# A change to a kernel

A Trainium2 kernel in raw Bass. Each change is traced through the code before it is run; then its result is given, and at the end why.

## The inputs

From the reference program:

~~~python
D_MODEL = 1024
BATCH = 1
SEQ = 1024
DEPTH = 1
CHUNK = 64
D_MIX = D_MODEL
RET_WIDTH = D_MIX // 2
RET_HEADS = 4
RET_DK = RET_WIDTH // RET_HEADS
RET_DV = RET_WIDTH // RET_HEADS
ROPE_BASE = 10000.0
GLA_WIDTH = D_MIX - RET_WIDTH
GLA_HEADS = 4
GLA_KEY_WIDTH = GLA_WIDTH // 2
GLA_DK = GLA_KEY_WIDTH // GLA_HEADS
GLA_DV = GLA_WIDTH // GLA_HEADS
GLA_GATE_RANK = 16
GLA_GATE_TAU = 16.0
D_FF = 4 * D_MODEL
LN_EPS = 1e-5
DEEPNORM_ALPHA = (2.0 * DEPTH) ** 0.25
DEEPNORM_BETA = (8.0 * DEPTH) ** -0.25
IN_SPLITS = (RET_WIDTH, RET_WIDTH, RET_WIDTH, RET_WIDTH,
             GLA_KEY_WIDTH, GLA_KEY_WIDTH, GLA_WIDTH, GLA_WIDTH, GLA_GATE_RANK)
D_IN_PROJ = sum(IN_SPLITS)
VALUE_SLOTS = (2, 6)
_first_inputs = first_inputs
_narrow_inputs = first_inputs
MEM_LEN = 256
D_MIX_2 = D_MODEL
SSD_WIDTH = D_MIX_2 // 2
SSD_HEAD_DIM = 64
SSD_HEADS = SSD_WIDTH // SSD_HEAD_DIM
SSD_GROUPS = 2
SSD_HEADS_PER_GROUP = SSD_HEADS // SSD_GROUPS
SSD_STATE = 128
SSD_CONV = 4
def setup_inputs(seed=0):
    out = dict(first_inputs(seed))
    for name, value in second_inputs(seed + 1).items():
        if name != "x":
            out[name + "_2"] = value
    return out
def setup_inputs(seed=0):
    import zlib
    import numpy as np
    out = dict(_drawn_inputs(seed))
    spreads = {}
    factors = {}
    for name, (base, spread) in spreads.items():
        noise = np.random.default_rng([zlib.crc32(name.encode()), seed]).standard_normal(out[name].shape)
        drawn = base * np.exp(spread * noise) if base else spread * noise
        out[name] = jnp.asarray(drawn.astype(out[name].dtype))
    for name, factor in factors.items():
        out[name] = (out[name] * factor).astype(out[name].dtype)
    return out
~~~

## The kernel

This version passes the check below. Parts that the changes do not touch are left out, as marked.

~~~python
from contextlib import ExitStack
import numpy as np
import concourse.bass as bass
from concourse import mybir
P = 128
SEQ = 1024
D = 1024
TT = SEQ // P
KT = D // P
HALF = 512
CHUNK = 64
EPS = 1e-5
# ... lines 13 to 39 left out
for _pr in range(2):
    MIX1[f"gg{_pr}"] = [(3072 + _pr * 256, 256)]
# ... lines 42 to 45 left out
MIX2.update(dt=[(1536, 8)], s5rg=[(1544, 512)], rgg=[(2056, 256)])
def chunk_places(chunks):
    places, at = {}, 0
    for name, pieces in chunks.items():
# ... lines 50 to 76 left out
        ret[:, 0, h] = np.exp(lg[h] * np.abs(m - n)) * seen * P ** -0.5
        ret[:, 1, h] = (np.exp(lg[h] * (n + 1.0)) * P ** -0.5) * np.ones((P, 1))
    k_decay = np.exp(lg[None, :] * (P - 1.0 - i)[:, None]).astype(f)
    same = (m // CHUNK) == (n // CHUNK)
    gla = np.empty((P, 2, 2, P), f)
    gla[:, :, 0] = (same & (m <= n))[:, None]
    gla[:, :, 1] = (same & (m > n))[:, None]
    base = np.concatenate([np.eye(P), m <= n, m > n, np.ones((P, P))], axis=1).astype(f)
    iota1 = np.ones((P, 1), f) * (np.arange(SEQ, dtype=f))[None, :]
    return {"k_rope": rope, "k_ret": ret, "k_gla": gla, "k_base": base, "k_decay": k_decay, "k_iota": iota1,
            "block_decay": [float(np.exp(lg[h] * P)) for h in range(4)]}
def program(nc, I, out, block_decay):
    ctx = ExitStack()
    with ctx:
        def sb(name, shape, dt=F32):
            return ctx.enter_context(nc.sbuf_tensor(name, shape, dt))
        def sem(name):
            return ctx.enter_context(nc.semaphore(name))
        R = sb("R", [P, TT, D])
        XT = sb("XT", [P, 2, KT, SEQ], F16)
        Hf = sb("Hf", [P, 8192])
        H = Hf[:, :].bitcast(F16).rearrange("p (l k n) -> p l k n", l=2, k=KT)
        WS = sb("WS", [P, 2, 2048])
        WB = sb("WB", [P, 2, 2, 4096], F16)
        S = sb("S", [P, 15, 1024])
        BASE = sb("BASE", [P, 4, P])
        COL = sb("COL", [P, NCOLS])
        ST = sb("ST", [P, 8, 12])
        MV = sb("MV", [P, 8, 2])
        SD = sb("SD", [P, 3, 8])
        MODC = sb("MODC", [P, 4, 8])
        SM = sb("SM", [P, 88])
        PS = ctx.enter_context(nc.psum_tensor("PS", [P, 8, 512], F32))
        IDENT, LE, GT, ONES = (BASE[:, i, :] for i in range(4))
        TMP = S[:, 13:15, :].rearrange("p a n -> p (a n)").rearrange("p (q n) -> p q n", n=HALF)
        def col(name, i=0, n=1):
            at = COLS[name][0] + i
            return COL[:, at:at + n]
        w_loaded = [sem("w_loaded0"), sem("w_loaded1")]
        w_stage_free = sem("w_stage_free")
        w_hi = sem("w_hi")
        w_split = sem("w_split")
        w_used = sem("w_used")
        job_done = sem("job_done")
        side_done = sem("side_done")
        evac = [sem(f"evac{b}") for b in range(8)]
        tmp_full = sem("tmp_full")
        piece_done = sem("piece_done")
        var_ready = sem("var_ready")
        sd_ready = sem("sd_ready")
# ... lines 127 to 133 stand in the diff
        late_in = [sem("late_in0"), sem("late_in1")]
        late_used = sem("late_used")
        gate_b_in = sem("gate_b_in")
        silu_c = sem("silu_c")
        modc_ready = sem("modc_ready")
        par_in = {n: sem(f"par_{n}") for n in ("ret", "gla", "ln1", "ln2", "rg", "s5", "iota", "ln1_2", "ln2_2", "ln3_2")}
        rows_ready = sem("rows_ready")
        mix_a = sem("mix_a")
        mix_v = sem("mix_v")
        stored = sem("stored")
        w_out, w_ff1, w_ff2 = (I[k][0] for k in ("w_out", "w_ff1", "w_ff2"))
        w_out2, w1_2, w2_2 = (I[k][0] for k in ("w_out_2", "mlp_w1_2", "mlp_w2_2"))
        w_ada = I["w_ada"].rearrange("p (c j n) -> p c j n", c=12, j=8)
        def by_k(w):
            return w.rearrange("(k p) n -> p k n", p=P)
        NF = 4096 // HALF
        def wide(c, n=HALF):
            return WB[:, c % 2, :, 0:8 * n].rearrange("p l (k n) -> p l k n", k=8)
        def deep(c):
            return WB[:, c % 2, :, :].rearrange("p l (k n) -> p l k n", k=4)
        def rank_pair(hf, l):
            return WB[:, 0, 0, hf * 128:(hf + 1) * 128].rearrange("p (k l n) -> p k l n", k=4, l=2)[:, :, l, :]
        names = ["glr"] + [f"ret{h}" for h in range(4)]
        for pr in range(2):
            names += [f"gg{pr}", f"gla{pr}"]
        names += ["out0", "out1"]
        C = {n: i for i, n in enumerate(names)}
        C["mlp1"] = len(names)
        C["end1"] = C["mlp1"] + 2 * NF
        names2 = ["z", "ssd0", "dt", "wk0", "wk1", "ssd1", "wv0", "wv1", "s5rg", "rgg", "o2_0", "o2_1",
                  "wq0", "wq1", "wo0", "wo1"]
        for i, n in enumerate(names2):
            C[n] = C["end1"] + i
        C["mlp2"] = C["end1"] + len(names2)
        N_CHUNKS = C["mlp2"] + 2 * NF
        N_ENGINES = 3
        def unit(mem, i, n=1):
            return mem[:, i:i + n, :].rearrange("p a n -> p (a n)")
        RU = {n: unit(S, i) for n, i in dict(qr=0, kr=1, qh=2, kh=3, sw=4, cos=5, sin=6, v=7, g0=10).items()}
        RU.update({n: unit(R, i) for n, i in dict(qd=0, kn=1, a=2, rs=3, on=4, g1=5).items()})
# ... lines 174 to 181 stand in the diff
        ret_units, gla_units = RU, GU
        def ret_wide(h):
            return 6 + 9 * h
        def gla_wide(pr):
            return 47 + 15 * pr
        LATE_JOBS = (4, 16, 25, 34, 43, 55, 56, 57)
        ADA = [Hf[:, q * 2048:(q + 1) * 2048] for q in range(4)]
        ADA += [XT[:, :, :, :].rearrange("p l k n -> p (l k n)").bitcast(F32)[:, q * 2048:(q + 1) * 2048]
                for q in (1, 3)] + [unit(S, 0, 2), unit(S, 2, 2)]
        ADA_CHUNK = (0, 2, 1, 3)
        QUADS = [(0, 0), (0, 1), (4, 0), (4, 1)]
        LATE = [Hf[:, 2048:4096], Hf[:, 6144:8192]]
        GATE_ROWS = {0: (9, 0), 1: (9, 1), 6: (12, 0), 7: (12, 1)}
        def mod_columns(chunk):
            v = {0: 0, 1: 1, 3: 2, 4: 3}[chunk // 2]
            return MODC[:, v, 4 * (chunk % 2):4 * (chunk % 2) + 4], col("b_mod", 8 * v + 4 * (chunk % 2), 4)
        def ret_side(h, what, g):
            return 16 + 10 * h + {"sc": 0, "kt": 2, "u": 4, "o": 6, "mt": 8}[what] + g
        def gla_side(pr):
            return 56 + 24 * pr
        WIDE = {"out": 70}
        SIDE = {"out": 104, "mlp1": 120}
        PIECES = {"mlp1": 128, "o2": 156, "wo": 188}
        def mv_ret(h, what):
            return 3 * h + {"rot": 1, "states": 2, "gated": 3}[what]
        def mv_gla(pr, what):
            return 12 + 4 * pr + {"sums": 1, "scaled": 2, "states": 3, "gated": 4}[what]
        def ma_gla(pr, i):
            return 2 * pr + i + 1
        def ret_v_jobs(h):
            return range(ret_wide(h) + 5, ret_wide(h) + 9)
        def ret_qk_jobs(h):
            at = ret_wide(h)
            return (at + 1 if h == 0 else at, at + 2, at + 3, at + 4)
        def need_wide(eng, j):
            eng.wait_ge(evac[j % 4], j // 4 + 1)
        def need_wide_all(eng, jobs):
            for j in jobs:
                need_wide(eng, j)
        def need_side(eng, k):
            eng.wait_ge(evac[4 + k % 4], k // 4 + 1)
        def need_side_done(eng, k):
            eng.wait_ge(side_done, k + 1)
        XU = XT[:, :, :, :].rearrange("p l k n -> p (l k n)").bitcast(F32).rearrange("p (a n) -> p a n", a=8)
        YZ = unit(S, 0, 4).rearrange("p (t n) -> p t n", t=TT)
        SSD_T = [S[:, 4 + f, :] for f in range(4)]
        XDT = unit(S, 4, 2).rearrange("p (t n) -> p t n", t=TT)
        XN = unit(S, 8, 2).rearrange("p (t n) -> p t n", t=TT)
        BN = S[:, 10, :]
        RAW = [S[:, 11, :], S[:, 12, :]]
        WT = [S[:, 11, i * HALF:(i + 1) * HALF] for i in range(2)]
# ... lines 233 to 246 left out
        KTC = unit(S, 4, 2).rearrange("p (k m) -> p k m", k=KT)
# ... lines 248 to 251 left out
        OUT_ORDER = [(n, t) for first in (0, 4) for n in range(2) for t in range(first, first + 4)]
# ... lines 253 to 323 left out
        S5_SETUP = dict(c=S[:, 0:2, :], b=S[:, 2:4, :], step_c=S[:, 4:6, :], fold_c=S[:, 10:12, :], tmp=S[:, 8, :],
# ... lines 325 to 331 left out
        SB5 = dict(cos=[half(S[:, 14, :], 0), Hf[:, 6144:6656]], sin=[half(S[:, 14, :], 1), Hf[:, 6656:7168]],
# ... lines 333 to 336 left out
                   cos_im=S[:, 6, 256:256 + PAIRS + 1], k0=S[:, 6, 0:256], bt=S[:, 4:6, :],
# ... lines 338 to 341 left out
        def _(sp):
            sp.dma_start(BASE[:], I["k_base"].rearrange("p (a n) -> p a n", a=4)).then_inc(consts_in, 16)
            sp.dma_start(COL[:], I["cols"]).then_inc(consts_in, 16)
            for i in range(4):
                sp.dma_start(R[:, 2 * i:2 * i + 2, :], I["x"][0].rearrange("(t p) f -> p t f", p=P)[:, 2 * i:2 * i + 2, :]
# ... lines 347 to 361 left out
            def wide_chunk(c, pieces):
                width = sum(n for _, _, n in pieces)
                for hf in range(2):
                    dst = WS[:, hf, 0:4 * width].rearrange("p (k n) -> p k n", k=4)
                    at, parts = 0, []
                    for src, first, n in pieces:
                        parts.append((dst[:, :, at:at + n], by_k(src)[:, 4 * hf:4 * hf + 4, first:first + n]))
                        at += n
                    stage(c, hf, parts)
            def mix_chunk(name):
                src, (at, n) = (I["w_mix"], MIX1_AT[name]) if name in MIX1 else (I["w_mix_2"], MIX2_AT[name])
# ... lines 373 to 392 left out
            for h in range(4):
                mix_chunk(f"ret{h}")
                if h == 0:
                    for i, at in enumerate((2 * D, 5 * D)):
                        sp.dma_start(S[:, (9, 12)[i], :], I["b_ada"][:, at:at + D].to_broadcast([P, D])
                                     ).then_inc(gate_b_in, 16)
            for pr in range(2):
                mix_chunk(f"gg{pr}")
# ... lines 401 to 408 left out
            for g in range(2):
# ... lines 410 to 412 left out
                for n in range(2):
                    wide_chunk(C[("wk", "wv")[g] + str(n)], [(I[("xa_wk_2", "xa_wv_2")[g]][0], n * HALF, HALF)])
# ... lines 415 to 418 left out
            for n in range(2):
                wide_chunk(C[f"wq{n}"], [(I["xa_wq_2"][0], n * HALF, HALF)])
            for n in range(2):
                wide_chunk(C[f"wo{n}"], [(I["xa_wo_2"][0], n * HALF, HALF)])
# ... lines 423 to 428 left out
        def _(pool):
# ... lines 430 to 456 left out
            def residual(tail, first, rows_at):
                pool.wait_ge(ln_rows, tail + 1)
                need_side_done(pool, SIDE[first] + 15)
                pool.wait_ge(piece_done, PIECES[first])
                for t in range(TT):
                    pool.tensor_tensor(R[:, t, :], R[:, t, :], S[:, rows_at, :], ALU.mult)
                    pool.drain()
                    pool.tensor_tensor(R[:, t, :], R[:, t, :], S[:, rows_at + 1, :], ALU.add)
# ... lines 465 to 489 left out
            for t in range(TT):
                pool.wait_ge(rows_ready, 8 * 6 + t + 1)
                pool.tensor_tensor(R[:, t, :], R[:, t, :], S[:, 0, :], ALU.mult)
                pool.drain()
                pool.tensor_tensor(R[:, t, :], R[:, t, :], S[:, 1, :], ALU.add)
                pool.drain().then_inc(res_ready, 1)
        @block.tensor
        def _(pe):
# ... lines 498 to 513 left out
            def gemm(o, lhs, rhs, n, first=True, last=True):
                for k in range(n):
                    (ah, al), (bh, bl) = lhs(k), rhs(k)
                    pe.matmul(o, ah, bh, start=(first and k == 0), stop=False, skip_group_check=True)
# ... lines 518 to 556 left out
            def quad(q):
                k0, hf = QUADS[q]
                for k in range(k0, k0 + 4):
                    transpose_rows(lambda t: R[:, t, :], 4 * hf, k)
# ... lines 561 to 606 left out
            def gate_job(pr, j):
                W = wide(C[f"gg{pr}"], 256)
# ... lines 609 to 615 left out
            for h in range(-1, 4):
# ... lines 617 to 621 left out
                for j in range(8):
# ... lines 623 to 675 left out
                    if j == 7:
# ... lines 677 to 683 left out
                        for g in range(2):
                            b = side_bank()
                            for u in range(4):
                                n = (4 * g + u) * P
                                mm = pe.transpose(PS[:, b, u * P:(u + 1) * P], RU["on"][:, n:n + P], IDENT)
# ... lines 689 to 694 left out
            for pr in range(2):
# ... lines 696 to 700 left out
                for hf in range(2):
                    b = side_bank()
                    side_end(pe.matmul(PS[:, b, :], GU["gw"][0:32, pr * P:(pr + 1) * P],
# ... lines 704 to 714 left out
                for g in range(2):
                    b = side_bank()
                    for u in range(4):
                        n = (4 * g + u) * P
                        mm = pe.transpose(PS[:, b, u * P:(u + 1) * P], GU["ebl"][:, n:n + P], IDENT)
                    side_end(mm)
                for j in range(TT):
                    b = side_bank()
                    hh, r = j % 2, slice(64 * (j % 2), 64 * (j % 2) + 64)
                    for u in range(2):
                        t = 2 * (j // 2) + u
                        for f, (ks, qs) in enumerate((("e2", "p1"), ("e1", "p2"))):
# ... lines 727 to 733 left out
                for g in range(4):
# ... lines 735 to 738 left out
                    for u in range(4):
                        c = 8 * (g // 2) + 2 * u + g % 2
                        r, t = slice(64 * (c % 2), 64 * (c % 2) + 64), c // 2
# ... lines 742 to 747 left out
                for g in range(4):
# ... lines 749 to 753 left out
                    for u in range(4):
                        t = 4 * (g % 2) + u
                        for hh in (g // 2,):
# ... lines 757 to 761 left out
                            for cc in range(2):
# ... lines 763 to 765 left out
                                r = slice(64 * hh, 64 * hh + 64)
                                mm = pe.matmul(PS[64 * cc:64 * cc + 64, b, at:at + P],
                                               GU["eb"][r, c * 64:c * 64 + 64], GU["st"][r, c, :],
# ... lines 769 to 777 left out
                on3 = GU["on"].rearrange("p (t n) -> p t n", t=TT)
# ... lines 779 to 792 left out
            def out_projection(c0, A, src, ks=range(KT), started=False):
                for n, t in OUT_ORDER:
# ... lines 795 to 797 left out
                    if started and n == 0 and t < 4:
                        gemm(PS[:, J[0] % 4, :], lambda k: hilo(A, 6 + k, t * P, (t + 1) * P),
                             lambda k: hilo(W, 6 + k, 0, HALF), 2, first=False).then_inc(job_done, 1)
# ... lines 801 to 870 left out
            mlp(C["mlp1"], lambda t: R[:, t, :], False, 4)
# ... lines 872 to 1028 left out
            for j in range(9):
                tile = slice(j * P, (j + 1) * P)
                if j == 2:
                    pe.wait_ge(s5_bt_in, 16)
                    b = side_bank()
                    for jj in range(8):
                        t = slice(jj * P, (jj + 1) * P)
# ... lines 1036 to 1046 left out
                if j >= 1:
                    jj = j - 1
                    tile = slice(jj * P, (jj + 1) * P)
                    first, last = jj % 4 == 0, jj % 4 == 3
                    if first:
# ... lines 1052 to 1056 left out
                    pe.matmul(PS[:, odd, :], B["c"][:, 0, tile], h[:, 1:], start=first, stop=False, skip_group_check=True)
                    pe.matmul(PS[:, even, :], B["step_c"][:, 0, tile], h[:, 0:PAIRS], start=first, stop=False,
# ... lines 1059 to 1067 left out
                    if last:
                        f = jj // 4
                        need_side(pe, SIDE["s5"] + 4)
                        mm = pe.matmul(PS[:, even, :], B["k0"][:, f * P:(f + 1) * P], half(S[:, f, :], 0),
# ... lines 1072 to 1085 left out
            out_projection(C["o2_0"], H, lambda t: R[:, t, :], range(4, 8))
# ... lines 1087 to 1156 left out
            out_projection(C["wo0"], H, lambda t: R[:, t, :], started=True)
# ... lines 1158 to 1160 left out
        def _(act):
# ... lines 1162 to 1190 left out
            def normalise(dst, t):
                NT[0] += 1
                act.wait_ge(norm_ready, NT[0])
                act.activation(dst, R[:, t, :], ACT.Identity, scale=SD[:, 2, t:t + 1],
# ... lines 1195 to 1204 left out
            def round_part(c, hf):
                round_half(c % 2, hf, 4 * narrow.get(c, HALF), loaded_at[c], c + 1)
            def round_chunk(c):
                for hf in range(2):
                    round_part(c, hf)
# ... lines 1210 to 1222 left out
            def quad(q):
                k0, hf = QUADS[q]
                act.wait_ge(modc_ready, 1 + q // 2)
                for k in range(k0, k0 + 4):
# ... lines 1227 to 1230 left out
            round_chunk(C["glr"])
            quad(1)
            quad(2)
            act.dma_start(S[:, 11, :].rearrange("p (a h n) -> p a h n", a=2, h=4), I["k_ret"]).then_inc(par_in["ret"], 16)
            act.dma_start(S[:, 5:7, :], I["k_rope"]).then_inc(par_in["ret"], 16)
            quad(3)
            barrier(1)
            round_chunk(C["ret0"])
# ... lines 1239 to 1242 left out
            round_chunk(C["ret1"])
            RU = ret_units
            gg3 = gla_units["gg"].rearrange("p (t n) -> p t n", t=TT)
# ... lines 1246 to 1253 left out
            for h in range(-1, 4):
                nxt = h < 3
                if nxt:
                    if h >= 0:
                        act.wait_ge(mix_v, mv_ret(h, "rot"))
                    for j in range(4):
                        if j == 1 and h >= 0:
                            J[0] += 1
                        b = wide_in()
                        if j == 1 and h >= 0:
                            for g in range(2):
                                K[0] = ret_side(h, "kt", g)
                                if h >= 1 and g == 0:
                                    need_side_done(act, ret_side(h - 1, "u", 1))
                                bb = side_in()
                                act.activation(RU["kn"][:, g * HALF:(g + 1) * HALF], PS[:, bb, :], ACT.Copy,
                                               scale=col("k_decay", h)).then_inc(evac[bb], 1)
                        dst = RU["qr"] if j < 2 else RU["kr"]
                        act.activation(dst[:, (j % 2) * HALF:(j % 2 + 1) * HALF], PS[:, b, :],
                                       ACT.Copy, scale=UNSCALE).then_inc(evac[b], 1)
                else:
                    for g in range(2):
                        K[0] = ret_side(h, "kt", g)
                        if g == 0:
                            need_side_done(act, ret_side(h - 1, "u", 1))
                        bb = side_in()
                        act.activation(RU["kn"][:, g * HALF:(g + 1) * HALF], PS[:, bb, :], ACT.Copy,
                                       scale=col("k_decay", h)).then_inc(evac[bb], 1)
                if not nxt:
                    gates(1)
                    round_chunk(C["gg1"])
                load_late(h + 2)
                for j in range(4):
                    if nxt:
                        b = wide_in()
                        if j == 0 and h >= 0:
                            need_side_done(act, ret_side(h, "o", 1))
                        if j == 0 and h >= 1:
                            act.wait_ge(mix_v, mv_ret(h - 1, "gated"))
                        src = PS[:, b, :].rearrange("p (t n) -> p t n", t=2)
                        act.activation(RU["v"][:, j * 256:(j + 1) * 256].rearrange("p (t n) -> p t n", t=2),
                                       src[:, :, 0:P], ACT.Copy, scale=UNSCALE)
                        act.activation(RU[f"g{(h + 1) % 2}"][:, j * 256:(j + 1) * 256].rearrange(
                            "p (t n) -> p t n", t=2), src[:, :, P:256], ACT.Silu, scale=UNSCALE).then_inc(evac[b], 1)
                    if j == 1 and h >= 0:
                        root(8)
                if nxt:
                    round_chunk(C[("ret2", "ret3", "gg0", "gla0")[h + 1]])
                if h >= 0:
                    for g in range(2):
                        K[0] = ret_side(h, "mt", g)
                        bb = side_in()
                        to_tmp(PS[:, bb, :], ACT.Copy, col("ret_norm", h)).then_inc(tmp_full, 1)
            barrier(2)
            act.dma_start(S[:, 11, 0:512].rearrange("p (a b n) -> p a b n", a=2, b=2),
# ... lines 1309 to 1314 stand in the diff
                k0 = gla_side(pr)
                if pr == 1:
                    act.wait_ge(mix_v, mv_gla(0, "gated"))
                    gates(0)
                def queries_keys():
                    for j in range(4):
                        b = wide_in()
                        dst = GU["q"] if j < 2 else GU["k"]
                        act.activation(dst[:, (j % 2) * HALF:(j % 2 + 1) * HALF], PS[:, b, :], ACT.Copy,
                                       scale=(0.125 if j < 2 else 1.0) * UNSCALE).then_inc(evac[b], 1)
                if pr == 0:
                    queries_keys()
                K[0] = k0
                for hf in range(2):
                    b = side_in()
                    z = GU["e1"][:, hf * HALF:(hf + 1) * HALF]
                    act.activation(z, PS[:, b, :], ACT.Identity, bias=col("gate_b", pr)).then_inc(evac[b], 1)
                act.drain()
                act.activation(GU["e2"], GU["e1"], ACT.Abs)
                act.drain()
                act.activation(GU["e2"], GU["e2"], ACT.Exp, scale=-1.0)
                act.drain()
                act.activation(GU["e2"], GU["e2"], ACT.Ln, bias=1.0).then_inc(mix_a, 1)
                if pr == 1:
                    queries_keys()
                def values(j):
                    b = wide_in()
                    act.activation(v3[:, 2 * j:2 * j + 2, :], PS[:, b, :].rearrange("p (t n) -> p t n", t=2),
                                   ACT.Copy, scale=UNSCALE).then_inc(evac[b], 1)
                for j in range(3):
                    values(j)
                act.wait_ge(mix_v, mv_gla(pr, "sums"))
                act.activation(GU["e1"], GU["bm"], ACT.Exp, scale=1 / 16)
                act.activation(GU["e2"], GU["bm"], ACT.Exp, scale=-1 / 16)
                act.activation(GU["eb"], GU["b"], ACT.Exp, scale=1 / 16)
                act.activation(GU["ebl"], GU["ebl"], ACT.Exp, scale=1 / 16)
                b3 = GU["b"].rearrange("p (c n) -> p c n", n=CHUNK)
                act.activation(SM[:, 16:32].rearrange("p (c n) -> p c n", n=1), b3[:, :, 63:64], ACT.Exp,
                               scale=1 / 16).then_inc(mix_a, 1)
                values(3)
                if pr == 0:
                    J[0] += 3
                for g in range(2):
                    b = side_in()
                    act.activation(GU["kn"][:, g * HALF:(g + 1) * HALF], PS[:, b, :],
                                   ACT.Copy).then_inc(evac[b], 1)
                round_chunk(C[("gla1", "out1")[pr]])
                root(8)
# ... lines 1363 to 1368 stand in the diff
                        b = side_in()
                        to_tmp(PS[:, b, :], ACT.Copy, col("gla_norm", 2 * pr + hh)).then_inc(tmp_full, 1)
            barrier(3)
            def columns_half(scale, bias):
                for k in range(KT):
                    b = side_in()
                    to_tmp(PS[:, b, :], ACT.Identity, scale(k), bias(k)).then_inc(tmp_full, 1)
            def load_rows(name, w, bias, at=0):
                act.dma_start(S[:, at, :], w.to_broadcast([P, D])).then_inc(par_in[name], 16)
                act.dma_start(S[:, at + 1, :], bias.to_broadcast([P, D])).then_inc(par_in[name], 16)
            def norm_tail(roots, scale, bias, first, early=False):
                if early:
                    round_chunk(first)
                for t in range(TT):
# ... lines 1383 to 1399 stand in the diff
            def mlp(c0, name, lnw, lnb, last):
                def hidden(extra_j, extra_q, setup=None):
                    for i in range(8):
                        j = J[0]
                        J[0] += 1
                        if setup is not None:
                            setup(i)
                        act.wait_ge(job_done, j + 1 + extra_j)
                        q = Q[0]
                        to_tmp(PS[:, j % 4, :], ACT.Relu, scale=UNSCALE * F_SCALE ** 0.5, extra=extra_q)
                        act.drain()
                        act.activation(TMP[:, q % 4, :], TMP[:, q % 4, :], ACT.Square).then_inc(tmp_full, 1)
                def round_next(c, i=0):
                    for hf in range(2):
                        round_half(c % 2, hf, 2048, loaded_at[c] + 64 * i, c + 1 + 4 * i)
                q = lambda i: S5Q[:, i, :]
                def s5_setup(i):
                    if i == 1:
                        act.wait_ge(s5_free, 1)
                        act.dma_start(S5_SETUP["c"].rearrange("p a n -> p (a n)"),
                                      I["s5_c"].rearrange("p i j n -> p (i j n)")).then_inc(s5_raw_in, 16)
                        act.dma_start(S5_SETUP["b"].rearrange("p a n -> p (a n)"),
                                      I["s5_b"].rearrange("p i j n -> p (i j n)")).then_inc(s5_raw_in, 16)
                        act.activation(q(0), col("log_step", 0, 8), ACT.Exp).then_inc(s5_a, 1)
                    if i == 4:
                        act.wait_ge(s5_p, 1)
                        act.activation(q(3), q(1), ACT.Exp)
                        act.activation(q(4), q(1), ACT.Tanh, scale=0.5)
                        act.activation(q(6), q(2), ACT.Abs)
                        act.activation(q(5), q(2), ACT.Sin, scale=TWO_PI)
                        act.activation(q(7), q(2), ACT.Sin, scale=TWO_PI / 2)
                        act.drain()
                        act.activation(q(6), q(6), ACT.Sin, scale=-TWO_PI, bias=HALF_PI).then_inc(s5_a, 1)
                    if i == 7:
                        act.wait_ge(s5_p, 2)
                        for k, n in enumerate((12, 9)):
                            act.dma_start(S5_LAMBDA[k].rearrange("(p j) -> p j", p=P), q(n)).then_inc(lambda_out, 16)
                hidden(0, 0, None if last else s5_setup)
                with act.Fori(0, 3) as i:
                    for u in range(2):
                        round_next(c0 + 2 + 2 * u, i)
                        hidden(48 * i, 16 * i)
                        J[0] += 16
                        round_next(c0 + 3 + 2 * u, i)
                J[0] += 96
                Q[0] += 32
                round_next(c0 + 14)
                if not last:
                    act.wait_ge(lambda_out, 32)
                    act.wait_ge(s5_p, 3)
                    for k in range(2):
# ... lines 1451 to 1462 left out
                if last:
                    for t in range(TT):
                        root_at(t)
                        normalise(R[:, t, :], t)
                    for t in range(TT):
                        act.wait_ge(res_ready, 24 + t + 1)
                        act.dma_start(out[0].rearrange("(t p) f -> p t f", p=P)[:, t, :],
                                      R[:, t, :]).then_inc(stored, 16)
                    act.wait_ge(stored, 16 * TT)
                else:
                    norm_tail(1, lambda k: col("ln2_w", k), lambda k: col("ln2_b", k), C["z"], early=True)
            K[0] = SIDE["mlp1"]
            J[0] = 86
            mlp(C["mlp1"], "ln2", I["ln2_w"], I["ln2_b"], False)
            act.wait_ge(job_done, WIDE["z"])
            for m in range(2):
                act.dma_start(VE[m], I["mem_2"][0].rearrange("(m p) f -> p m f", p=P)[:, m, :]).then_inc(mem_in, 16)
# ... lines 1480 to 1484 left out
            round_chunk(C["dt"])
# ... lines 1486 to 1490 left out
            for g in range(2):
# ... lines 1492 to 1508 left out
                round_chunk(C[("wk0", "wv1")[g]])
# ... lines 1510 to 1525 left out
                for t in range(TT):
# ... lines 1527 to 1536 left out
                    if g == 0 and t < 2:
                        round_part(C["wk1"], t)
                    if t in (4, 5):
                        round_part(C[("ssd1", "s5rg")[g]], t - 4)
                    if t == 7:
                        round_chunk(C[("wv0", "rgg")[g]])
# ... lines 1543 to 1556 left out
            act.dma_start(SB5["iota"], I["k_iota"][:, 0:PAIRS]).then_inc(par_in["iota"], 16)
            act.dma_start(S[:, 12, 0:512].rearrange("p (i f n) -> p i f n", i=2, f=2), I["rg_w"]).then_inc(par_in["rg"], 16)
            act.dma_start(S[:, 12, 512:1024].rearrange("p (k e) -> p k e", k=2),
                          I["s5_glu_w_2"][0].rearrange("(k p) e -> p k e", p=P)).then_inc(par_in["rg"], 16)
# ... lines 1561 to 1570 left out
            round_chunk(C["o2_0"])
# ... lines 1572 to 1576 left out
            round_chunk(C["o2_1"])
            act.dma_start(XU[:, 0:2, :].rearrange("p a n -> p (a n)"),
                          I["s5_b"].rearrange("p i j n -> p (i j n)")).then_inc(par_in["s5"], 16)
# ... lines 1580 to 1619 left out
            act.dma_start(SB5["bt"].rearrange("p a n -> p (a n)"),
                          I["s5_bt"].rearrange("p i j n -> p (i j n)")).then_inc(s5_bt_in, 16)
# ... lines 1622 to 1624 left out
            act.activation(B["k0"], PS[:, b, 0:256], ACT.Copy).then_inc(evac[b], 1)
# ... lines 1626 to 1640 left out
            load_rows("ln1_2", I["ln1_g_2"], I["ln1_b_2"])
# ... lines 1642 to 1651 left out
            for n in range(2):
                for hh in range(2):
# ... lines 1654 to 1659 left out
                    for q in range(4):
# ... lines 1661 to 1663 left out
                        if q >= 2:
                            need_side_done(act, att_side(h, "t", q - 2))
                        elif h:
                            need_side_done(act, att_side(h - 1, "t", 2 + q))
# ... lines 1668 to 1680 left out
                        if h == 0 and q == 1:
                            round_chunk(C["wo0"])
                        if h == 2 and q == 3:
                            round_chunk(C["wo1"])
# ... lines 1685 to 1692 left out
            load_rows("ln2_2", I["ln2_g_2"], I["ln2_b_2"])
            norm_tail(1, lambda k: col("ln2_g_2", k), lambda k: col("ln2_b_2", k), C["mlp2"])
            mlp(C["mlp2"], "ln3_2", I["ln3_g_2"], I["ln3_b_2"], True)
        @block.vector
        def _(dve):
# ... lines 1698 to 1721 left out
            def inv_root(n, eps, at=None):
                c = slice(0, n) if at is None else slice(at, at + 1)
# ... lines 1724 to 1736 left out
            for t in range(TT):
                if t % 2 == 0:
                    dve.wait_ge(x_part[t // 2], 16)
                stats(R[:, t, :], t, D)
# ... lines 1741 to 1744 left out
            for t in range(TT):
                dve.tensor_scalar(R[:, t, :], R[:, t, :], MV[:, t, 0:1], SD[:, 2, t:t + 1],
# ... lines 1747 to 1802 left out
            def quad(q):
                k0, hf = QUADS[q]
                c = slice(hf * HALF, (hf + 1) * HALF)
                for k in range(k0, k0 + 4):
# ... lines 1807 to 1840 left out
            def rotate(h):
                need_wide_all(dve, ret_qk_jobs(h))
                if h >= 1:
                    need_side_done(dve, ret_side(h - 1, "o", 1))
# ... lines 1845 to 1856 left out
            for h in range(4):
# ... lines 1858 to 1869 left out
                for g in range(2):
                    K[0] = ret_side(h, "u", g)
                    b = side_in()
                    for u in range(4):
# ... lines 1874 to 1880 left out
                        else:
                            dve.drain()
                            last = dve.scalar_tensor_tensor(nxt, RU["rs"][:, n * P:(n + 1) * P], block_decay[h],
# ... lines 1884 to 1891 left out
                head_norm(8, src, lambda i: RU["on"][:, i * P:(i + 1) * P], None, True)
# ... lines 1893 to 1896 left out
                dve.tensor_tensor(RU["on"], RU["on"], RU[f"g{h % 2}"], ALU.mult).then_inc(mix_v, 1)
# ... lines 1898 to 1906 left out
            for pr in range(2):
                k0 = gla_side(pr)
                dve.wait_ge(mix_a, ma_gla(pr, 0))
                dve.scalar_tensor_tensor(GU["e1"], GU["e1"], 0.0, GU["e2"], ALU.min, ALU.subtract)
                dve.drain()
                for c in range(16):
                    cc = slice(c * CHUNK, (c + 1) * CHUNK)
                    dve.tensor_tensor_scan(GU["b"][:, cc], ONES[:, 0:CHUNK], GU["e1"][:, cc], 0.0,
# ... lines 1915 to 1918 left out
                dve.tensor_tensor(chunks(GU["ebl"]), b3[:, :, 63:64].to_broadcast([P, 16, CHUNK]), b3, ALU.subtract)
# ... lines 1920 to 1925 left out
                dve.tensor_tensor(GU["p1"], GU["q"], GU["e1"], ALU.mult)
                dve.tensor_tensor(GU["p2"], GU["q"], GU["e2"], ALU.mult)
                dve.drain()
                dve.tensor_tensor(GU["e1"], GU["k"], GU["e1"], ALU.mult)
                dve.tensor_tensor(GU["e2"], GU["k"], GU["e2"], ALU.mult)
                dve.tensor_tensor(GU["eb"], GU["q"], GU["eb"], ALU.mult)
                dve.tensor_tensor(GU["ebl"], GU["k"], GU["ebl"], ALU.mult)
                dve.drain().then_inc(mix_v, 1)
                K[0] = k0 + 4
# ... lines 1935 to 1943 left out
                for g in range(2):
                    banks = (side_in(), side_in())
                    for u in range(8):
# ... lines 1947 to 1953 left out
                        else:
                            dve.drain()
                            last = dve.scalar_tensor_tensor(GU["st"][:, c + 1, :], GU["st"][:, c, :],
# ... lines 1957 to 1960 left out
                for i in range(2):
# ... lines 1962 to 1964 left out
                    head_norm(8, src, lambda x: GU["on"][:, x * 256 + i * P:x * 256 + (i + 1) * P], None, False)
                    dve.drain().then_inc(evac[b0], 1)
                    dve.sem_inc(evac[b1], 1)
                dve.tensor_tensor(GU["on"], GU["on"], GU["gg"], ALU.mult)
                dve.drain().then_inc(mix_v, 1)
                for hh in range(2):
                    for hf in range(2):
                        b = 4 + K[0] % 4
                        K[0] += 1
                        split_piece(b, H[:, 0, 4 + 2 * pr + hh, hf * HALF:(hf + 1) * HALF],
                                    H[:, 1, 4 + 2 * pr + hh, hf * HALF:(hf + 1) * HALF])
            barrier(3)
            def scale_rows(at=0):
                for i in range(at, at + 2):
                    dve.tensor_scalar(S[:, i, :], S[:, i, :], ALPHA, None, ALU.mult)
                return dve.drain()
            def hand_over(t):
                dve.scalar_tensor_tensor(SM[:, 40 + t:41 + t], MV[:, t, 0:1], -1.0, SD[:, 2, t:t + 1],
                                         ALU.mult, ALU.mult)
                dve.drain().then_inc(norm_ready, 1)
            def norm_rows(t, eps, plain=True):
                stats(R[:, t, :], t, D)
                dve.drain()
                inv_root(1, eps, at=t)
                if plain:
                    return hand_over(t)
                dve.scalar_tensor_tensor(R[:, t, :], R[:, t, :], MV[:, t, 0:1], S[:, 0, :], ALU.subtract, ALU.mult)
                dve.drain()
                return dve.scalar_tensor_tensor(R[:, t, :], R[:, t, :], SD[:, 2, t:t + 1], S[:, 1, :], ALU.mult,
                                                ALU.add)
            def wide_job(at, n, t):
                j = at + OUT_ORDER.index((n, t))
                dve.wait_ge(job_done, j + 1)
                return j % 4
            def gated_add(b, t, n, gate, first, scale):
                r = R[:, t, n * HALF:(n + 1) * HALF]
                tmp = S[:, 6, (t % 2) * HALF:(t % 2 + 1) * HALF]
                if gate is None:
                    dve.scalar_tensor_tensor(r, PS[:, b, :], 1 / (W_SCALE * scale), r, ALU.mult,
                                             ALU.add).then_inc(evac[b], 1)
                    return
                dve.scalar_tensor_tensor(tmp, PS[:, b, :], 1 / (W_SCALE * scale), S[:, gate, n * HALF:(n + 1) * HALF],
                                         ALU.mult, ALU.mult).then_inc(evac[b], 1)
                dve.drain()
                if first:
                    dve.scalar_tensor_tensor(r, r, ALPHA, tmp, ALU.mult, ALU.add)
                else:
                    dve.tensor_tensor(r, r, tmp, ALU.add)
            def norm_twice(t):
                norm_rows(t, EPS, plain=False)
                dve.drain()
                stats(R[:, t, :], t, D)
                dve.drain()
                inv_root(1, EPS * ALPHA ** 2, at=t)
# ... lines 2019 to 2025 stand in the diff
                dve.drain()
                gated_add(wide_job(at, 0, t), t, 0, 9, True, M_SCALE)
            dve.wait_ge(par_in["ln1"], 32)
            scale_rows()
            for t in range(TT):
                dve.drain()
                gated_add(wide_job(at, 1, t), t, 1, 9, True, M_SCALE)
                dve.drain()
# ... lines 2034 to 2039 stand in the diff
            columns_half(1, XT)
            J[0] += 2 * TT
            def mlp(gate, par, last):
                def hidden(par_, extra_q, setup=None):
                    for j in range(8):
                        hf, f = j // 4, j % 4
                        bank = J[0] % 4
                        J[0] += 1
                        split_piece(bank, H[:, 0, 4 * par_ + f, hf * HALF:(hf + 1) * HALF],
                                    H[:, 1, 4 * par_ + f, hf * HALF:(hf + 1) * HALF], extra_q)
                        if setup is not None:
                            setup(j)
                def down(extra_j, tail):
                    for j in range(16):
                        jj = J[0]
                        J[0] += 1
                        dve.drain()
                        dve.wait_ge(job_done, jj + 1 + extra_j)
                        gated_add(jj % 4, j // 2, j % 2, gate, False, F_SCALE)
                        if tail and j % 2 == 1:
                            dve.drain()
                            norm_rows(j // 2, EPS)
                            if j == 7 and not last:
                                columns_half(0, XT)
                hidden(0, 0, None if last else s5_setup)
                with dve.Fori(0, 3) as i:
                    for u in range(2):
                        hidden((u + 1) % 2, 16 * i)
                        if last and u == 0:
                            dve.wait_ge(res_ready, 24)
                        down(48 * i, False)
                J[0] += 96
                Q[0] += 32
                hidden(1, 0, None if last else s5_steps)
                down(0, False)
                if not last:
                    dve.wait_ge(par_in[par], 32)
                    scale_rows(8).then_inc(ln_rows, 1)
                down(0, True)
                if not last:
                    columns_half(1, XT)
            q = lambda i: S5Q[:, i, :]
            def tt(o, a, b, op):
                dve.tensor_tensor(o, a, b, op)
                dve.drain()
            def fold(dst_re, dst_im, re, im):
                by_tile = lambda x: x.rearrange("p (j n) -> p j n", j=8)
                cre, cim, tmp = S5_SETUP["c"][:, 0, :], S5_SETUP["c"][:, 1, :], S5_SETUP["tmp"]
                dve.tensor_tensor(by_tile(dst_re), by_tile(cre), spread(q(re), P), ALU.mult)
                dve.tensor_tensor(by_tile(tmp), by_tile(cim), spread(q(im), P), ALU.mult)
                dve.tensor_tensor(by_tile(dst_im), by_tile(cre), spread(q(im), P), ALU.mult)
# ... lines 2091 to 2221 left out
            for g in range(2):
                for f in range(4):
# ... lines 2224 to 2226 left out
                    if g and f == 0:
                        need_side_done(dve, ssd_side(0, 7, "y"))
# ... lines 2229 to 2235 left out
                hs = slice(4 * g, 4 * g + 4)
# ... lines 2237 to 2374 left out
            for j in range(8):
# ... lines 2376 to 2379 left out
                need_side_done(dve, s5_side(j, 1))
# ... lines 2381 to 2472 left out
def packed(x):
# ... lines 2474 to 2497 left out
    for name, (at, n) in COLS.items():
# ... lines 2499 to 2532 left out
def kernel(**inputs):
# ... lines 2534 to 2537 left out
    I = {n: nc.dram_tensor(f"in_{n}", a.shape, F32, kind="ExternalInput").ap() for n, a in arrays.items()}
    out = nc.dram_tensor("out_0", (1, SEQ, D), F32, kind="ExternalOutput").ap()
    program(nc, I, out, decay)
    r = _run(nc, [{f"in_{n}": a for n, a in arrays.items()}], core_ids=[0])
    return r.results[0]["out_0"]
~~~

## The check

Each version is built for the chip and then run in the instruction-level simulator with its race detector on. The run must end, and the outputs must be finite and agree with the reference within bounds. A version can fail by a data race, a semaphore race, a deadlock, NaN or inf, wrong values, a read of memory that it has not written, or a refusal by the build. The simulator fills memory that was never written with NaN and refuses most reads of bytes that still belong to an earlier tile.

## Change 1, to the kernel above

~~~diff
--- before.py
+++ after.py
@@ -127,7 +127,7 @@
         norm_ready = sem("norm_ready")
         phase_end = sem("phase_end")
         consts_in = sem("consts_in")
-        x_in = sem("x_in")
+        x_in = [sem("x_in0"), sem("x_in1")]
         x_part = [sem(f"x_part{i}") for i in range(4)]
         ada_in = [sem(f"ada_in{q}") for q in range(8)]
         ada_acc = sem("ada_acc")
@@ -174,8 +174,8 @@
         RU["mask"] = lambda h: S[:, 11, h * P:(h + 1) * P]
         RU["qdec"] = lambda h: S[:, 11, (4 + h) * P:(5 + h) * P]
         GU = {n: unit(S, i) for n, i in dict(q=0, k=1, b=2, bm=3, glr=8, kn=10).items()}
-        GU.update({n: unit(R, i) for n, i in dict(e1=0, e2=1, eb=2, ebl=3, p1=4, p2=5).items()})
-        GU.update(v=unit(S, 4, 2), gg=unit(R, 6, 2), on=unit(R, 0, 2), gw=S[:, 11, 512:768],
+        GU.update({n: unit(R, i) for n, i in dict(eb=0, ebl=1, p1=2, p2=3, e1=4, e2=5).items()})
+        GU.update(v=unit(S, 4, 2), gg=unit(R, 6, 2), on=unit(R, 4, 2), gw=S[:, 11, 512:768],
                   masks=S[:, 11, 0:512].rearrange("p (a n) -> p a n", a=4),
                   a=unit(S, 0, 4).rearrange("p (h t f n) -> p h t f n", h=2, t=TT, f=2),
                   st=unit(S, 6, 2).rearrange("p (c n) -> p c n", n=P))
@@ -1309,6 +1309,9 @@
                           I["k_gla"]).then_inc(par_in["gla"], 16)
             for l in range(2):
                 act.dma_start(S[16 * l:16 * l + 16, 11, 512:768], I["gla_gate_w"][0]).then_inc(par_in["gla"], 16)
+            def load_x(hf):
+                t = slice(4 * hf, 4 * hf + 4)
+                act.dma_start(R[:, t, :], I["x"][0].rearrange("(t p) f -> p t f", p=P)[:, t, :]).then_inc(x_in[hf], 16)
             GU = gla_units
             v3 = GU["v"].rearrange("p (t n) -> p t n", t=TT)
             for pr in range(2):
@@ -1363,6 +1366,9 @@
                 root(8)
                 if pr == 0:
                     round_chunk(C["out0"])
+                else:
+                    need_side_done(act, k0 + 19)
+                    load_x(0)
                 K[0] = k0 + 20
                 for hh in range(2):
                     for hf in range(2):
@@ -1383,17 +1389,14 @@
                     for _ in range(roots):
                         root_at(t)
                     normalise(S[:, 2 + t % 4, :] if roots == 2 else R[:, t, :], t)
+                    if not early and t in (2, 3):
+                        round_part(first, t - 2)
                     if t == 3:
-                        if not early:
-                            round_chunk(first)
                         columns_half(scale, bias)
-                if roots == 2:
-                    round_chunk(first + 1)
                 columns_half(scale, bias)
-                if roots == 1:
-                    round_chunk(first + 1)
+                round_chunk(first + 1)
             K[0] = SIDE["out"]
-            act.dma_start(R[:], I["x"][0].rearrange("(t p) f -> p t f", p=P)).then_inc(x_in, 16)
+            load_x(1)
             load_rows("ln1", I["ln1_w"], I["ln1_b"])
             J[0] += 16
             norm_tail(2, lambda k: MODC[:, 3, k:k + 1], lambda k: MODC[:, 2, k:k + 1], C["mlp1"])
@@ -2019,7 +2022,7 @@
                 hand_over(t)
             K[0] = SIDE["out"]
             J[0] = WIDE["out"]
-            dve.wait_ge(x_in, 16)
+            dve.wait_ge(x_in[0], 16)
             late_adds = {2: (4, 5), 3: (6, 7)}
             at = J[0]
             for t in range(4):
@@ -2034,6 +2037,8 @@
                 norm_twice(t)
                 for u in late_adds.get(t, ()):
                     dve.drain()
+                    if u == 4:
+                        dve.wait_ge(x_in[1], 16)
                     gated_add(wide_job(at, 0, u), u, 0, 9, True, M_SCALE)
                 if t == 3:
                     columns_half(0, XT)
~~~

### Trace

1. The diff, hunk by hunk.
- H1: `x_in` becomes two semaphores, `x_in0` and `x_in1`.
- H2: the GLA units in R move. eb, ebl, p1, p2 take 0 to 3, e1 and e2 take 4 and 5, and `on` takes 4 to 5. gg stays at 6 to 7.
- H3: `load_x(hf)` on ACT loads R tiles 4hf to 4hf+3 and adds 16 to `x_in[hf]`.
- H4: for pr 1, ACT waits `need_side_done(act, k0 + 19)` and calls `load_x(0)`.
- H5: in `norm_tail`, the rounding of `first` splits over t = 2 and t = 3. `round_chunk(first + 1)` always follows the second `columns_half`. `load_x(1)` replaces the whole load.
- H6: DVE waits `x_in[0]` before its adds.
- H7: DVE waits `x_in[1]` at u == 4.

2. H2, the map. The old places were e1=0, e2=1, eb=2, ebl=3, p1=4, p2=5, on=0..1. The new ones send 0→4, 1→5, 2→0, 3→1, 4→2, 5→3. `on` covered e1 and e2 before and covers them now. Inside GLA this is a pure renaming: no two names share bytes that did not share them before. R has 8 units and gg still ends at 7, so nothing leaves the tensor.

3. H2, the border with retention. Does the first GLA write hit live retention data? ACT writes e1 (R4) and e2 (R5) first. R4 was `RU["on"]` and R5 was `g1`. For h = 3, DVE reads g1 in `dve.tensor_tensor(RU["on"], RU["on"], RU[f"g{h % 2}"], ALU.mult).then_inc(mix_v, 1)`. PE then transposes `RU["on"]`, and ACT drains both "mt" jobs through `side_in` before `barrier(2)`. ACT therefore stands after the last reader of both units, and the barrier follows. The first writes to R0 and R1 are the exps of eb and ebl, later than the old e1 write to R0. R2 and R3 are first written by DVE, in the p1 and p2 products, also after the barrier.

4. H4, the job count. Side jobs of one pair in PE order: gate matmuls for hf 0, 1 give k0+0..1. The ebl transposes give k0+2..3. `for j in range(TT)` gives k0+4..11, matching DVE's `K[0] = k0 + 4`. The first four-trip loop gives k0+12..15 and the second, which reads `GU["eb"]`, gives k0+16..19. The `on` transposes are k0+20..23, matching `K[0] = k0 + 20`. For pr 1, k0 = 80, so the wait is side_done >= 100, met when job 99 ends.

5. H4, does `load_x(0)` overwrite a live unit? It writes R0..R3.
- ebl: PE transposes, jobs 82 and 83.
- p1, p2: the scores, jobs 84 to 91.
- eb: read as the lhs in jobs 96 to 99.

The Trainium skill's page on TensorE says matmuls complete in program order, so 100 covers all of these reads. DVE's products into eb, ebl, p1 and p2 end at `dve.drain().then_inc(mix_v, 1)`. PE's score jobs need those products, although that PE wait itself is not printed. ACT's own exps into eb and ebl precede `mix_a`, which feeds DVE. The DMA is thus ordered after each writer through mix_a, mix_v and side_done. The jobs left, 100 to 103, read `on3`, which is R4..R5, disjoint from the load. Under the old map `on` was R0..R1 and this load would have hit it; the move in H2 closes that.

6. H4, can the new wait block? Two `root(8)` calls precede it (one in the printed kernel, one as diff context). They serve the two `head_norm(8, ...)` calls of `for i in range(2)`. The second needs DVE statistics over outputs of the last banks, so job 99 is essentially over when ACT arrives. PE needs nothing from ACT for job 99 that comes after this point. No cycle.

7. H5, `load_x(1)`. It writes R4..R7 after `barrier(3)`. The readers of `on` are jobs 100 to 103, whose banks ACT drained itself. gg is read by DVE in `dve.tensor_tensor(GU["on"], GU["on"], GU["gg"], ALU.mult)` before those jobs. Both are finished.

8. H6 and H7, DVE reads of R. The first loop touches tiles 0..3, n = 0, after `x_in[0]` >= 16. Iterations t = 0, 1, 2 add n = 1 to tiles 0..2 and normalise. After `norm_twice(2)`, u = 4 is the first touch of tiles 4..7, and the wait stands directly before that `gated_add`. u = 5, 6, 7 and t = 4..7 follow in DVE order. Each semaphore has one DMA and one target of 16, so the skill's DMA warning about two transfers in flight sharing a semaphore does not arise. ACT reads R or writes its normalised rows only after `norm_ready`, which follows DVE's wait.

9. H5, does `round_part(first, 0)` after t = 2 deadlock? `first` is mlp1, chunk 11, slot 1, last held by out0 (chunk 9). PE job order is (0,0..3), (1,0..3), (0,4..7), (1,4..7), so out0 is last read in job 11, on bank 3, which needs job 7's evacuation. Job 7 is (1,3), added by DVE at the start of iteration t = 3. Before that DVE does `hand_over(2)` (its roots for t = 2 are already given), then late adds 4 and 5, jobs 8 and 9. Those need evacuations of jobs 4 and 5, already made. Job 10 needs job 6, added at t = 2. So DVE passes job 7 without ACT, PE finishes job 11, out0 is released and ACT goes on to the t = 3 roots, for which DVE then waits. The cycle does not form, provided PE releases out0 after job 11. That release line is left out. If the release came only after job 15, job 15 would need job 11's add, behind `norm_twice(3)`, and ACT would block. The printed lines do not show which.

10. Other non-early tails, such as `C["mlp2"]`, get the same split. The DVE code before them is left out, but the same order of jobs needs only evacuation 7 before release of the n = 0 chunk. The early tail (`C["z"]`) skips the split and keeps its order.

11. H5, rounding `first + 1` after the last `columns_half` for roots == 2. Rounding order by chunk is unchanged: 11 half 0, 11 half 1, 12, so counters keep their sequence. Does the second column half need chunk 12? Its jobs are transposes of normalised rows, with DVE splitting the pieces. The roots == 1 tails already used this order, the one for `C["mlp2"]` with the same ACT `mlp` following. Rows S[2 + t % 4] for t = 4 are rewritten after the first `columns_half`, which drains the transposes of t = 0..3, as before.

12. Names and legality. `load_x` is defined before the pr loop and uses no name of that loop. The DMA is DRAM to SBUF fp32 from ACT with no cast, 128 partitions, 4 tiles of 1024. No printed use of the bare `x_in` remains in the region touched; left-out lines cannot be checked.

13. Weighing. No fault was found on printed lines. The riskiest new access is the early DMA into R0..R3 while GLA pair 1 is finishing, closed by `need_side_done(act, k0 + 19)` with `on=unit(R, 4, 2)`. The leftover risk is a deadlock from the earlier `round_part`, should out0's release be late. The forecast is a pass.

Verdict before the run: it passes the check (chance of passing: 84 in 100).

### Result

The version passed the check.

## Why change 1 passed

A near version failed with a semaphore race:

~~~text
SemaphoreRace: DVE (I-14575) waits for semaphore $123 x_in >= 16, which can be met by Activation (I-11790) (incremented it to 16) and also by Activation (I-11805) (incremented it to 32): on hardware the wait may pass after either.
~~~

From that version to this one:

~~~diff
--- before.py
+++ after.py
@@ -128,5 +128,5 @@
         phase_end = sem("phase_end")
         consts_in = sem("consts_in")
-        x_in = sem("x_in")
+        x_in = [sem("x_in0"), sem("x_in1")]
         x_part = [sem(f"x_part{i}") for i in range(4)]
         ada_in = [sem(f"ada_in{q}") for q in range(8)]
@@ -1312,5 +1312,5 @@
             def load_x(hf):
                 t = slice(4 * hf, 4 * hf + 4)
-                act.dma_start(R[:, t, :], I["x"][0].rearrange("(t p) f -> p t f", p=P)[:, t, :]).then_inc(x_in, 16)
+                act.dma_start(R[:, t, :], I["x"][0].rearrange("(t p) f -> p t f", p=P)[:, t, :]).then_inc(x_in[hf], 16)
             GU = gla_units
             v3 = GU["v"].rearrange("p (t n) -> p t n", t=TT)
@@ -2023,5 +2023,5 @@
             K[0] = SIDE["out"]
             J[0] = WIDE["out"]
-            dve.wait_ge(x_in, 16)
+            dve.wait_ge(x_in[0], 16)
             late_adds = {2: (4, 5), 3: (6, 7)}
             at = J[0]
@@ -2039,5 +2039,5 @@
                     dve.drain()
                     if u == 4:
-                        dve.wait_ge(x_in, 32)
+                        dve.wait_ge(x_in[1], 16)
                     gated_add(wide_job(at, 0, u), u, 0, 9, True, M_SCALE)
                 if t == 3:
~~~

The change splits the reload of x. `load_x(0)` is issued while GLA pair 1 is finishing and `load_x(1)` after `barrier(3)`. The easiest place to break is the completion count that DVE waits for. The near version kept one `x_in` for both loads, and its message says the wait `x_in >= 16` could be met by one Activation increment (to 16) or by the other (to 32). Nothing ordered the second load's increment after the first wait, or after the first load's increment, which that wait counted. The Trainium skill's DMA page gives the reason: a DMA's semaphore is raised by up to 16 engines separately, so two loads in flight can fill each other's count. DVE could then add onto tiles 0 to 3 before they land.

Here `.then_inc(x_in[hf], 16)` gives each load its own semaphore. `dve.wait_ge(x_in[0], 16)` stands before the first adds, and `dve.wait_ge(x_in[1], 16)` before `u == 4`, the first touch of tiles 4 to 7. Each wait has one possible source.

The early load's other risk is overwriting live GLA units. `need_side_done(act, k0 + 19)` waits for side_done 100, after the last PE read of eb, and `on=unit(R, 4, 2)` keeps the later transposes off R0 to R3. The rule comes from the message and that page.

On a chip. No chip run of this version is shown, and a pass in the simulator leaves that open.

The trace in hindsight. The forecast was right. Step 8 decided it: one DMA and one target per semaphore, with the second wait before `u == 4`. Step 5 closed the overwrite.

Step 3 is partly false: "The first writes to R0 and R1 are the exps of eb and ebl". DVE's subtract into `GU["ebl"]` writes R1 before that exp, still after e1 and `barrier(2)`.

Step 9 is false in "on bank 3": job 11 is 70 + 11 = 81, and 81 % 4 is bank 1. The need for job 7's evacuation stands.

Steps 9 and 10 left the release of out0 and the code before mlp2 open, on left-out lines. The pass settles that neither blocks in the simulator. Step 6 rested on a left-out `head_norm` source.

To carry over. When one DMA that a semaphore counts is split into two that may be in flight together, give each its own semaphore, or check that the increment of any load on the same semaphore that a wait does not count is ordered after that wait or after the increments that it counted; check too that each wait stands before the first touch of the tiles of the loads that it counts.
